# A change to a kernel

A Trainium2 kernel in raw Bass. Each change is traced through the code before it is run; then its result is given, and at the end why.

## The inputs

From the reference program:

~~~python
D_MODEL = 1024
BATCH = 1
SEQ = 512
DEPTH = 2
DEC_BATCH = 8
DEC_SEQ = 8
PAST_LEN = 2048
PAGE_SIZE = 128
HEAD_DIM = 64
MIX_WIDTH = D_MODEL
NSA_HEADS = 8
NSA_KV_HEADS = 2
NSA_GROUP = NSA_HEADS // NSA_KV_HEADS
NSA_WIDTH = NSA_HEADS * HEAD_DIM
KV_W = NSA_KV_HEADS * HEAD_DIM
CONV_CH = MIX_WIDTH - NSA_WIDTH
N_BRANCH = 3
CMP_BLOCK = 32
CMP_STRIDE = 16
CMP_HIDDEN = 128
SEL_BLOCK = 64
N_SELECT = 16
WINDOW = 512
CONV_WIDTH = 31
D_FF = 2816
FFN_CONV_WIDTH = 3
ROPE_THETA = 10000.0
EPS = 1e-6
Q_BLOCK = 128
GATE_COLS = NSA_HEADS * N_BRANCH
IN_COLS = NSA_WIDTH + 6 * KV_W + GATE_COLS + 2 * CONV_CH
kernel_name = "hymba_nsa_conformer_convffn_step"
~~~

The reference program's inputs, by name, type and shape:

~~~text
x_prompt: float32 [1, 512, 1024]
x_sample: float32 [8, 8, 1024]
cache_k_cmp: float32 [2, 160, 128, 2, 64]
cache_v_cmp: float32 [2, 160, 128, 2, 64]
cache_k_slc: float32 [2, 160, 128, 2, 64]
cache_v_slc: float32 [2, 160, 128, 2, 64]
state_k_win: float32 [2, 8, 512, 2, 64]
state_v_win: float32 [2, 8, 512, 2, 64]
state_conv: float32 [2, 8, 30, 512]
state_ffn_conv: float32 [2, 8, 2, 2816]
page_table: int32 [8, 16]
attn_norm: float32 [2, 1024]
w_in: float32 [2, 1024, 2328]
q_norm: float32 [2, 64]
k_norm: float32 [2, 3, 64]
kc_norm: float32 [2, 64]
cmp_pos: float32 [2, 32, 64]
cmp_w1_k: float32 [2, 2048, 128]
cmp_w2_k: float32 [2, 128, 64]
cmp_w1_v: float32 [2, 2048, 128]
cmp_w2_v: float32 [2, 128, 64]
conv_w: float32 [2, 31, 512]
conv_b: float32 [2, 512]
conv_ln_g: float32 [2, 512]
conv_ln_b: float32 [2, 512]
w_out: float32 [2, 1024, 1024]
ffn_norm: float32 [2, 1024]
w_up: float32 [2, 1024, 5632]
ffn_conv_w: float32 [2, 3, 2816]
ffn_conv_b: float32 [2, 2816]
w_down: float32 [2, 2816, 1024]
~~~

## The kernel

This version passes the check below. Parts that the changes do not touch are left out, as marked.

~~~python
from collections import defaultdict
from contextlib import ExitStack
import concourse.bass as bass
import numpy as np
from concourse import mybir
F32 = mybir.dt.float32
BF16 = mybir.dt.bfloat16
I32 = mybir.dt.int32
U32 = mybir.dt.uint32
ALU = mybir.AluOpType
ACT = mybir.ActivationFunctionType
X = mybir.AxisListType.X
ds = bass.ds
P = 128
DM, SEQ, DEPTH, DB, DS, PAST, PAGE = 1024, 512, 2, 8, 8, 2048, 128
HD, NH, NKV, G = 64, 8, 2, 4
CC = 512
DFF = 2816
WIN, CW, FW = 512, 31, 3
NSEL, SELB = 16, 64
CH = 128
EPS = 1e-6
SCALE = HD ** -0.5
NEG = -1e30
NS = DB * DS
NT = SEQ + NS
HN = NT // 2
KD = DM // P
CT = CC // P
FT = DFF // P
# ... lines 31 to 37 left out
CHUNK = 16
NPAIR = CHUNK // 2
NCS = (PAST - 32) // CHUNK + 1
NCP = (SEQ - 32) // CHUNK + 1
NBLK = PAST // SELB
NCAND = NBLK - 2
# ... lines 44 to 47 left out
FSEG = FW - 1 + DS
FS0 = FW - 1 + SEQ
FWD = FS0 + DB * FSEG
# ... lines 51 to 53 left out
def host_tables():
# ... lines 55 to 63 left out
    rope = np.ascontiguousarray(cs.transpose(1, 0, 2, 3)).reshape(P, 5 * 2 * half)
    q = np.arange(P)
    causal = np.zeros((P, SEQ), f)
    causal[:, SEQ - P:] = np.where(q[None, :] <= q[:, None], 0, NEG)
    cmpm = np.zeros((P, 4, NCP), f)
    seen = np.ones((P, 4), f)
# ... lines 70 to 75 left out
    winm = np.where(tok[None, :] > row[:, None], 0, NEG).astype(f)
    newm = np.where(np.arange(DS)[None, :] <= row[:, None], 0, NEG).astype(f)
    c0 = np.arange(NCS) * CHUNK
    s0 = np.arange(NBLK) * SELB
    ov = np.clip(np.minimum(c0[:, None] + 32, s0[None, :] + SELB) - np.maximum(c0[:, None], s0[None, :]), 0, 32)
    ov = (ov / f(32)).astype(f)[:, 1:1 + NCAND]
    ov = np.concatenate([ov, np.zeros((1, NCAND), f)], 0)
    lower = np.tile((np.arange(NCAND)[None, :] < np.arange(NCAND)[:, None]).astype(f).reshape(1, -1), (P, 1))
    rr = np.arange(P)
    grp = ((rr[:, None] // 32 == rr[None, :] // 32) & (rr[:, None] % DS == rr[None, :] % DS)).astype(f)
    sub = (np.arange(P) % (PAGE // CHUNK)).astype(f).reshape(P, 1)
# ... lines 87 to 91 left out
def host_layouts(a):
    f = np.float32
    x = np.concatenate([a["x_prompt"][0], a["x_sample"].reshape(NS, DM)], 0)
    xT = np.ascontiguousarray(x.T.reshape(KD, P, NT).transpose(1, 0, 2))
# ... lines 96 to 104 left out
    def cols(name, n):
# ... lines 106 to 129 left out
def build(nc, I, O):
    ctx = ExitStack()
    with ctx:
        def sb(name, shape, dt=F32):
            return ctx.enter_context(nc.sbuf_tensor(name, shape, dt))
        xT = sb("xT", [P, KD, NT])
        catT = sb("catT", [P, KD, NT])
        XC = sb("XC", [P, CT, XW])
        WR = sb("WR", [P, 4, KD, P])
        rA = sb("rA", [P, KD * NT])
        rB = sb("rB", [P, 2 * FT * P])
        rC = sb("rC", [P, FT * NT])
        rD = sb("rD", [P, 8192])
        ident = sb("ident", [P, P])
        ones = sb("ones", [P, P])
        causal = sb("causal", [P, SEQ])
        cmpm = sb("cmpm", [P, 4 * NCP])
        seen = sb("seen", [P, 4])
        winm = sb("winm", [P, WIN])
        newm = sb("newm", [P, DS])
        ov = sb("ov", [P, NCAND])
        lower = sb("lower", [P, NCAND * NCAND], BF16)
        grp = sb("grp", [P, P])
        rope = sb("rope", [P, 5 * HD])
        par = sb("par", [P, PARW])
        posb = sb("posb", [P, 2])
        MS = sb("MS", [P, 5 * 14])
        RS = sb("RS", [P, 5 * 14])
        KM = sb("KM", [P, 4])
        nhalf = sb("nhalf", [P, 14])
        KN = sb("KN", [P, P])
        QB = sb("QB", [P, DB, 64])
        GR = sb("GR", [P, NPR * 3])
        st = sb("st", [P, 48])
        MX = sb("MX", [P, P + 64])
# ... lines 165 to 170 stand in the diff
        ps = ctx.enter_context(nc.psum_tensor("ps", [P, 8, 512], F32))
        PV, FP = par[:, PV0:FP0], par[:, FP0:GN0]
        Gn, kcg, w2 = par[:, GN0:KG0], par[:, KG0:W20], par[:, W20:PARW]
        hT = rA[:, :].rearrange("p (k n) -> p k n", k=KD)
        WD = rB[:, :].rearrange("p (s n) -> p s n", s=2)
        Z = rC[:, 0:5 * QKVC].rearrange("p (t c) -> p t c", t=5)
        o = 5 * QKVC
        QT = rC[:, o:o + G * NT].rearrange("p (g n) -> p g n", g=G)
        o += G * NT
        KT = rC[:, o:o + 2 * NT].rearrange("p (b n) -> p b n", b=2)
        o += 2 * NT
# ... lines 182 to 190 left out
        wrf = WR[:, :, :, :].rearrange("p s k n -> p (s k n)")
        ZW = [[WD[:, 0, 0:KD * CHW], 0], [WD[:, 1, 0:KD * CHW], 0], [wrf[:, 0:KD * CHW], 0],
              [wrf[:, KD * CHW:KD * CHW * 3 // 2], catT[:, 0:3, :].rearrange("p k n -> p (k n)")[:, 0:KD * CHW // 2]]]
        kvc = [rB[:, 0:4096], wrf, rD[:, 0:4096]]
        actT = rC[:, :].rearrange("p (f n) -> p f n", f=FT)
        lowf = catT[:, 0:2, :].rearrange("p k n -> p (k n)")[:, 0:NCAND * NCAND]
# ... lines 197 to 204 left out
        S = rA[:, 0:2704]
# ... lines 206 to 214 left out
        nrs = rD[:, 1152:1728]
        gth = [rD[:, 2304 + 576 * i:2880 + 576 * i] for i in range(2)]
        GBf = [rD[:, 594 * i:594 * (i + 1)] for i in range(2)]
        gcf = [rD[:, 1188 + 594 * i:1782 + 594 * i] for i in range(2)]
        thf = [rD[:, 2376 + 594 * i:2970 + 594 * i] for i in range(2)]
        upf = [rD[:, 3564 + 576 * i:4140 + 576 * i] for i in range(2)]
        UH = [rD[:, 7160 + HN * i:7160 + HN * (i + 1)] for i in range(2)]
# ... lines 222 to 238 left out
        sh = {n: ctx.enter_context(nc.semaphore(n)) for n in names}
        def counter():
            seen_of = defaultdict(int)
            def count(name, k=1):
                seen_of[name] += k
                return sh[name], seen_of[name]
# ... lines 245 to 247 left out
        def halves(ap):
            return ap.rearrange("p (a n) -> p a n", a=2)
# ... lines 250 to 253 left out
        def _(sp):
            seen_of, count = counter()
            def ring(s, src):
                seen_of["unit_made"] += 1
                if seen_of["unit_made"] > 4:
                    sp.wait_ge(sh["unit_made"], seen_of["unit_made"] - 4)
                sp.dma_start(flat(WR[:, s]), src).then_inc(sh[f"wr_in{s}"], 16)
            def up_ring(l, n):
                s = (n + 4) % 6
                seen_of["unit_made"] += 1
                if n >= 2:
                    sp.wait_ge(sh["unit_made"], seen_of["unit_made"] - 6)
                sp.dma_start(flat(ring6[s]), I["w_up"][l, n]).then_inc(sh[f"wr_in{s}"], 16)
            def qkv(l, ch):
                sp.dma_start(WD[:, ch % 2, 0:KD * CHW], I["w_qkv"][l, ch]).then_inc(sh[f"wd_in{ch % 2}"], 16)
# ... lines 269 to 272 left out
            def fetch_cmp(l, b):
                at = rows_at(b)
                for g, page in enumerate(pages(b)):
                    sp.dma_start(kvc[at][:, 256 * g:256 * (g + 1)],
                                 I["kvc"][l, ds(page, 1)].rearrange("a p e -> (a p) e")).then_inc(sh[f"kv_in{at}"], 16)
            def fetch_window(l, p):
                for e in range(2):
                    sp.dma_start(KwT[p % 2][e], I["kwT"][l, 2 * p + e]).then_inc(sh[f"win_in{p % 2}"], 16)
                    sp.dma_start(vwin[p % 2][e], I["state_v_win"][l, 2 * p + e].rearrange("(p j) h d -> p (j h d)", j=4)).then_inc(sh[f"win_in{p % 2}"], 16)
# ... lines 282 to 287 left out
            def fetch_keys(l, p):
                for e in range(2):
                    for g, page in enumerate(pages(2 * p + e)):
                        sp.dma_start(ksT[e][:, P * g:P * (g + 1)],
                                     I["ksT"][l, ds(page, 1)].rearrange("a p e -> (a p) e")).then_inc(sh["ks_in"], 16)
            def down(l, m):
                sp.dma_start(WD[:, m % 2], I["w_down"][l, m]).then_inc(sh[f"wd_in{m % 2}"], 16)
            for i in range(4):
                sp.dma_start(xT[:, 2 * i:2 * i + 2, :], I["x"][:, 2 * i:2 * i + 2, :]).then_inc(sh[f"x_in{i}"], 16)
            sp.dma_start(pgs[:, :], I["page_table"].rearrange("b m -> (b m)").rearrange("(a n) -> a n", a=1)).then_inc(sh["pages_in"], 16)
            for l in range(DEPTH):
                for s in range(4):
                    ring(s, I["w_glu"][l, s])
                if l:
                    sp.wait_ge(*count("down_made", KD))
                for ch in range(2):
                    qkv(l, ch)
                if l:
                    sp.wait_ge(*count("ff_out", 16))
                sp.dma_start(rD[:, 4096:8192], I["w1"][l]).then_inc(sh["w1_in"], 16)
# ... lines 308 to 313 stand in the diff
                sp.wait_ge(*count("glu_done", CT))
                sp.dma_start(O["uc"][l], XC[:, :, SEQ:XW]).then_inc(sh["uc_out"], 16)
                sp.wait_ge(sh["pages_in"], 16)
                sp.wait_ge(*count("z_made", 20))
                fetch_cmp(l, 0)
                fetch_cmp(l, 1)
                sp.wait_ge(*count("conv_made", CT))
                sp.wait_ge(*count("uc_out", 16))
                if l + 1 < DEPTH:
                    sp.dma_start(XC[:, :, XS0:XW], I["hist"][l + 1].rearrange("p (c n) -> p c n", c=CT)).then_inc(sh["hist_in"], 16)
# ... lines 324 to 352 left out
                for s in range(4):
                    ring(s, I["w_out"][l, 4 + s])
                for n in range(2 * FT):
                    up_ring(l, n)
                sp.wait_ge(sh["unit_made"], seen_of["unit_made"])
                down(l, 1)
                if l + 1 < DEPTH:
                    sp.wait_ge(*count("act_done", FT))
                    sp.dma_start(par[:, :], I["par"][l + 1]).then_inc(sh["par_in"], 16)
# ... lines 362 to 364 left out
            for k in range(KD):
                sp.wait_ge(sh["x_upd"], (DEPTH * 2 - 1) * KD + k + 1)
                sp.dma_start(O["y"][:, k, :], xT[:, k, :]).then_inc(sh["y_out"], 16)
            sp.wait_ge(sh["y_out"], 16 * KD)
        @block.gpsimd
        def _(pool):
            seen_of, count = counter()
            pool.memset(ones[:, :], 1.0).then_inc(sh["const_ok"], 1)
# ... lines 373 to 380 stand in the diff
            def chunks(l, b):
                return idx[:, l * DB + b:l * DB + b + 1]
            def gather_values(l, p):
                for e in range(2):
                    gather(vsl[e], I["cache_v_slc"].rearrange("l n (c j) h d -> (l n c) (j h d)", j=CHUNK), chunks(l, 2 * p + e), "vs_in")
            def key_rsqrt(nb):
# ... lines 387 to 389 left out
            def layer(l):
# ... lines 391 to 401 left out
                for n, name in enumerate(order):
                    src = Z[0:NS, 4, KVB + n * P:KVB + (n + 1) * P]
                    dst = O["s_" + name][l] if n < 4 else O["s_" + name][l, :, WIN - DS:WIN]
                    pool.dma_start(dst.rearrange("b s h d -> b s (h d)"), src).then_inc(sh["kv_out"], 16)
# ... lines 406 to 409 left out
                        r0 = 64 * e + hg * DS
                        pool.dma_start(GR[r0:r0 + DS, :].rearrange("i (b r) -> i b r", b=NPR),
                                       gates_dram.rearrange("(b a i) (k r) -> i b a k r", a=2, i=DS, r=3)[:, :, e, hg, :]).then_inc(sh["gates_in"], 16)
                if l == 0:
                    for d, s in (("s_k_win", "state_k_win"), ("s_v_win", "state_v_win")):
                        pool.dma_start(O[d].rearrange("l b w h d -> (l b) (w h d)")[:, 0:(WIN - DS) * P],
# ... lines 416 to 421 stand in the diff
                        key_rsqrt(NCS)
                        key_rsqrt(NCS)
# ... lines 424 to 430 stand in the diff
                for f in range(FT):
                    pool.wait_ge(*count("gb_ready"))
                    gb = GBf[f % 2]
                    pool.tensor_copy(FS[:, f, 0:2], gb[:, FS0 - 2:FS0])
                    pool.tensor_copy(FS[:, f, 2:18].rearrange("p (b n) -> p b n", b=DB),
                                     gb[:, FS0:FWD].rearrange("p (b n) -> p b n", b=DB)[:, :, FSEG - 2:FSEG]).then_inc(sh["fs_saved"], 1)
                pool.wait_ge(sh["fs_saved"], (l + 1) * FT)
                pool.dma_start(O["ff"][l], flat(FS)).then_inc(sh["ff_out"], 16)
            for l in range(DEPTH):
                layer(l)
            pool.wait_ge(sh["ff_out"], 16 * DEPTH)
            pool.wait_ge(sh["bulk_out"], 32)
            pool.wait_ge(sh["uc_out"], 16 * DEPTH)
        @block.tensor
# ... lines 445 to 451 stand in the diff
                    ins = mm(ps[:, bank + hf, 0:HN], ones[:, :], bufs[k % 2][:, hf * HN:(hf + 1) * HN], start=k == 0, stop=k == n - 1)
                ins.then_inc(sh["sq_summed"], 1)
            def unit(w, rhs, bank, K=KD, each=None):
                for k in range(K):
                    if each:
                        pe.wait_ge(*count(each))
                    for hf in range(2):
                        ins = mm(ps[:, bank + hf, 0:HN], w[:, k * P:(k + 1) * P], rhs[:, k, hf * HN:(hf + 1) * HN],
                                 start=k == 0, stop=k == K - 1)
                return ins
# ... lines 462 to 472 stand in the diff
                    for ch in range(NCH):
                        if t == 0:
                            pe.wait_ge(*count(("wd_in0", "wd_in1", "zw_in2", "zw_in3")[ch], 32 if ch == 3 else 16))
                        if t >= 2:
                            pe.wait_ge(*count("z_kept"))
                        for k in range(KD):
                            w, at = (ZW[3][1], k - KD // 2) if ch == 3 and k >= KD // 2 else (ZW[ch][0], k)
                            ins = mm(ps[0:m, 4 * (t % 2) + ch, 0:CHW], hT[:, k, t * P:t * P + m], w[:, at * CHW:(at + 1) * CHW],
                                     start=k == 0, stop=k == KD - 1)
                        ins.then_inc(sh["z_made"], 1)
            def means(l):
                pe.wait_ge(*count("z_kept", 4))
                for c in range(CT):
                    pe.wait_ge(*count("conv_made"))
                    for hf in range(2):
                        ins = mm(ps[:, 5 + hf, 0:HN], ones[:, :], catT[:, CT + c, hf * HN:(hf + 1) * HN], start=c == 0, stop=c == CT - 1)
                ins.then_inc(sh["mu_made"], 1)
            def position_bias(l):
                pe.wait_ge(*count("w1_in", 16))
                for n in range(2):
                    for j in range(16):
                        ins = mm(ps[:, 7, n:n + 1], w1[n][:, j, :], PV[:, 152 + j:153 + j], start=j == 0, stop=j == 15)
# ... lines 495 to 526 left out
            def keys_T(nb):
                pe.wait_ge(*count("kn_made"))
                tr(ps[:, 6, P:P + nb], KN[0:nb, :], ident[0:nb, 0:nb]).then_inc(sh["kct_made"], 1)
# ... lines 530 to 556 left out
            def compress(l):
# ... lines 558 to 570 left out
                pe.wait_ge(*count("var_made"))
# ... lines 572 to 584 left out
            def prompt(l):
                def scores(v):
# ... lines 587 to 595 left out
                    mm(ps[:, 4, 0:2 * NCP], QT[:, g, t * P:(t + 1) * P], KcT[4][:, 0:2 * NCP], start=True, stop=True).then_inc(sh["sc_made"], 1)
                def next_bank():
                    seen_of["pt_kept"] += 1
                    if seen_of["pt_kept"] > 2:
                        pe.wait_ge(sh["pt_kept"], seen_of["pt_kept"] - 2)
                    return 6 + seen_of["pt_kept"] % 2
                def turn(v):
                    t, pb = v % 4, PB[v % 2]
                    for h in range(2):
                        pe.wait_ge(*count("p_ready"))
                        tiles = [(e, k) for e in range(2) for k in range(t + 1)]
                        for i in range(0, len(tiles), 4):
                            bank = next_bank()
# ... lines 609 to 611 left out
                    bank = next_bank()
# ... lines 613 to 615 left out
                def weigh(v):
                    t, pt = v % 4, PT[v % 2]
                    pe.wait_ge(sh["pt_kept"], seen_of["pt_kept"])
# ... lines 619 to 642 left out
            def decode(l):
# ... lines 644 to 650 left out
                for p in range(NPR):
# ... lines 652 to 680 left out
                    mm(ps[0:NCS, 5, 256:384], S[:, 2576:2576 + NCS], grp[:, :], start=True, stop=True).then_inc(sh["pct_made"], 1)
# ... lines 682 to 684 left out
                    mm(ps[:, 5, 384:384 + NCAND], PcT[0:NCS, :], ov[0:NCS, :], start=True, stop=True).then_inc(sh["imp_made"], 1)
# ... lines 686 to 720 left out
                    tr(ps[:, 1, 0:P], osb, ident[:, :]).then_inc(sh["ot_made"], 1)
                pe.wait_ge(sh["s_kept"], (l + 1) * NPR)
                pe.wait_ge(*count("conv_done", 4))
            def mix(l):
                for n in range(KD):
                    if n >= 3:
                        pe.wait_ge(*count("x_upd"))
                    ring_unit(n, catT, 2 * (n % 3)).then_inc(sh["unit_made"], 1)
# ... lines 729 to 732 left out
            def expand(l):
                def product(bank, w, h):
                    for k in range(4):
                        ins = mm(ps[:, bank, 0:HN], w[:, k, :], h[:, k, :], start=k == 0, stop=k == 3)
                    return ins
                def units(f):
                    return ring6[(2 * f + 4) % 6], ring6[(2 * f + 5) % 6]
                left, right = slice(0, HN), slice(HN, NT)
                def first(f):
# ... lines 742 to 776 stand in the diff
                pe.wait_ge(*count("p1_kept", 2))
                pe.wait_ge(*count("u_made"))
                pe.wait_ge(*count("c_taken"))
                pe.wait_ge(*count("fs_saved", FT))
            def contract(l):
                last = l == DEPTH - 1
                for m in range(KD):
# ... lines 784 to 786 left out
                    if m == 0:
                        for f in range(FT):
                            pe.wait_ge(*count("act_done"))
                            for hf in range(2):
                                ins = mm(ps[:, hf, 0:HN], WD[:, 0, f * P:(f + 1) * P], actT[:, f, hf * HN:(hf + 1) * HN],
                                         start=f == 0, stop=f == FT - 1)
                    else:
                        ins = unit(WD[:, m % 2], actT, 2 * (m % 2), FT)
# ... lines 795 to 802 left out
            for l in range(DEPTH):
                glu(l)
                if l == 0:
                    pe.wait_ge(sh["const_in"], 16 * 12)
# ... lines 807 to 812 left out
                expand(l)
                contract(l)
        @block.scalar
        def _(act):
            seen_of, count = counter()
            def copy(out, in_):
# ... lines 819 to 829 stand in the diff
                act.activation(buf[k % 2], src, ACT.Square).then_inc(sh["sq_made"], 1)
            def root(v):
                act.wait_ge(*count("var_made"))
                act.activation(v, v, ACT.Sqrt).then_inc(sh["std_made"], 1)
            def glu(l):
                for c in range(CT):
                    act.wait_ge(*count("unit_made", 2))
# ... lines 837 to 839 left out
                    act.activation(halves(gth[c % 2]), ps[:, b0:b0 + 2, 0:HN], ACT.Tanh, scale=0.5).then_inc(sh["glu_gate"], 1)
# ... lines 841 to 849 left out
            def z_kept(t, m):
                for ch in range(NCH):
                    act.wait_ge(*count("z_made"))
                    copy(Z[0:m, t, ch * CHW:(ch + 1) * CHW], ps[0:m, 4 * (t % 2) + ch, 0:CHW]).then_inc(sh["z_kept"], 1)
# ... lines 854 to 866 left out
            def turned_heads(t):
                m = TT[t][1]
                act.wait_ge(*count("tr_made"))
                copy(QT[:, :, t * P:t * P + m], ps[:, (2 * t) % 4, 0:G * m].rearrange("p (g n) -> p g n", g=G)).then_inc(sh["tr_kept"], 1)
                act.wait_ge(*count("tr_made"))
                copy(KT[:, :, t * P:t * P + m], ps[:, (2 * t + 1) % 4, 0:2 * m].rearrange("p (g n) -> p g n", g=2)).then_inc(sh["tr_kept"], 1)
# ... lines 873 to 889 left out
            def values_kept(nb, to, bank):
                act.wait_ge(*count("cmp_out"))
                copy(to[0:nb, :], ps[0:nb, bank, 0:P]).then_inc(sh["vct_kept"], 1)
            def keys_kept(nb, to):
                act.wait_ge(*count("kct_made"))
                copy(to[:, 0:nb], ps[:, 6, P:P + nb]).then_inc(sh["kct_kept"], 1)
            def compress(l):
# ... lines 897 to 900 left out
                copy(posb[:, :], ps[:, 7, 0:2]).then_inc(sh["posb_kept"], 1)
# ... lines 902 to 925 left out
                act.activation(KcT[4][:, 0:2 * NCP], ident[:, 0:2 * NCP], ACT.Copy, scale=0.0).then_inc(sh["kz_made"], 1)
# ... lines 927 to 929 left out
                copy(KcT[4][HD:P, NCP:2 * NCP], ps[HD:P, 6, P:P + NCP]).then_inc(sh["kct_kept"], 1)
# ... lines 931 to 933 left out
            def prompt(l):
# ... lines 935 to 943 left out
                def bank_kept(to, w):
# ... lines 945 to 947 left out
                    copy(to, ps[0:w, 6 + seen_of["pt_kept"] % 2, 0:k * P].rearrange("p (k n) -> p k n", n=P)).then_inc(sh["pt_kept"], 1)
# ... lines 949 to 952 left out
                def out_kept(v):
                    g, t = v // 4, v % 4
                    act.wait_ge(*count("o_made"))
                    copy(catT[:, g, t * P:(t + 1) * P], ps[:, 5, 0:P]).then_inc(sh["o_kept"], 1)
# ... lines 957 to 970 left out
                for c in range(CT):
# ... lines 972 to 974 left out
                    act.activation(thl[c % 2], catT[:, CT + c, :], ACT.Tanh, scale=0.5).then_inc(sh["ln_tanh"], 1)
                act.wait_ge(*count("conv_done", 2))
            def decode(l):
                for p in range(NPR):
# ... lines 979 to 986 left out
                    copy(PcT[0:NCS, :], ps[0:NCS, 5, 256:384]).then_inc(sh["pct_kept"], 1)
                    act.wait_ge(*count("stw_made"))
                    copy(PTS[1][:, 4:8, :], ps[:, 6, :].rearrange("p (k n) -> p k n", n=P)).then_inc(sh["stw_kept"], 1)
# ... lines 990 to 996 left out
                    for n in range(4):
                        act.wait_ge(*count("st_made"))
                        copy(PTS[n // 3][:, 4 * n % 12:4 * n % 12 + 4, :], ps[:, n, :].rearrange("p (k n) -> p k n", n=P)).then_inc(sh["st_kept"], 1)
                    act.wait_ge(*count("st_made"))
                    copy(PTS[1][0:DS, 8:10, :], ps[0:DS, 5, 0:2 * P].rearrange("p (k n) -> p k n", n=P))
                    copy(PTS[1][0:NCS, 10, :], ps[0:NCS, 5, 2 * P:3 * P]).then_inc(sh["st_kept"], 1)
# ... lines 1003 to 1011 left out
                    for h in range(2):
                        hp = slice(HD * h, HD * (h + 1))
                        ins = copy(catT[hp, 0:G, SEQ + 2 * p * DS:SEQ + 2 * (p + 1) * DS].rearrange("p g (e i) -> p e g i", e=2),
                                   ps[hp, 1, 0:P].rearrange("p (e h g i) -> p e h g i", e=2, h=2, g=G)[:, :, h])
                    ins.then_inc(sh["s_kept"], 1)
            def expand(l):
                act.wait_ge(*count("gb_zero"))
                act.wait_ge(*count("unit_made", KD))
                def kept(f):
                    act.wait_ge(*count("p1_made"))
                    if f >= 2:
                        act.wait_ge(*count("act_done"))
# ... lines 1024 to 1043 stand in the diff
            def x_updated(k):
                act.wait_ge(*count("x_upd"))
            squares(x_loaded)
            for l in range(DEPTH):
                glu(l)
                projected(l)
                compress(l)
# ... lines 1051 to 1056 left out
        @block.vector
        def _(dve):
            tt, ts, stt = dve.tensor_tensor, dve.tensor_scalar, dve.scalar_tensor_tensor
            seen_of, count = counter()
            def step(ins):
                ins.then_inc(sh["dve_step"], 1)
# ... lines 1063 to 1084 stand in the diff
                step(ts(gth[q], gth[q], 0.5, 0.5, ALU.mult, ALU.add))
                xc = XC[:, c, :]
                b0 = 4 * q
                tt(xc[:, CW - 1:CW - 1 + HN], gth[q][:, 0:HN], ps[:, b0, 0:HN], ALU.mult)
                tt(xc[:, CW - 1 + HN:XS0], gth[q][:, HN:SEQ], ps[:, b0 + 1, 0:SEQ - HN], ALU.mult)
                tt(xc[:, XS0:XW].rearrange("p (b n) -> p b n", b=DB)[:, :, CW - 1:XSEG],
                   gth[q][:, SEQ:NT].rearrange("p (b n) -> p b n", b=DB),
                   ps[:, b0 + 1, SEQ - HN:HN].rearrange("p (b n) -> p b n", b=DB), ALU.mult).then_inc(sh["glu_done"], 1)
            def taps(c, first, last):
                xc, yc = XC[:, c, :], catT[:, CT + c, :]
                xs = xc[:, XS0:XW].rearrange("p (b n) -> p b n", b=DB)
                ys = yc[:, SEQ:NT].rearrange("p (b n) -> p b n", b=DB)
                if first == 0:
                    dve.wait_ge(*count("glu_done"))
                for k in range(first, last):
                    w = PV[:, 16 + 34 * c + k:17 + 34 * c + k]
                    if k == 0:
                        bias = PV[:, 16 + 34 * c + CW:17 + 34 * c + CW]
                        ts(yc[:, 0:SEQ], xc[:, 0:SEQ], w, bias, ALU.mult, ALU.add)
                        ins = ts(ys, xs[:, :, 0:DS], w, bias, ALU.mult, ALU.add)
                    else:
                        stt(yc[:, 0:SEQ], xc[:, k:k + SEQ], w, yc[:, 0:SEQ], ALU.mult, ALU.add)
                        ins = stt(ys, xs[:, :, k:k + DS], w, ys, ALU.mult, ALU.add)
# ... lines 1108 to 1124 left out
            def head_means(t):
# ... lines 1126 to 1129 left out
                ts(ms, ms, 1.0 / HD, EPS, ALU.mult, ALU.add).then_inc(sh["head_ms"], 1)
# ... lines 1131 to 1164 left out
            def ln_centre():
                dve.wait_ge(*count("mu_made"))
                step(ts(halves(lnmu), ps[:, 5:7, 0:HN], 1.0 / CC, None, ALU.mult))
                for c in range(CT):
                    tt(catT[:, CT + c, :], catT[:, CT + c, :], lnmu, ALU.subtract).then_inc(sh["mu_taken"], 1)
            def ln_var():
                dve.wait_ge(*count("sq_summed", CT))
                ts(halves(lnrs), ps[:, 5:7, 0:HN], 1.0 / CC, EPS, ALU.mult, ALU.add).then_inc(sh["var_made"], 1)
            def ln_scale():
                for c in range(CT):
                    y = catT[:, CT + c, :]
                    step(tt(y, y, lnrs, ALU.mult))
                    ts(y, y, PV[:, 16 + 34 * c + 32:16 + 34 * c + 33], PV[:, 16 + 34 * c + 33:16 + 34 * c + 34], ALU.mult, ALU.add).then_inc(sh["ln_made"], 1)
            def gelu_in(n, nb, s):
# ... lines 1179 to 1182 left out
                stt(g, g, 1.0, x, ALU.add, ALU.mult).then_inc(sh["cmp_in"], 1)
                dve.wait_ge(*count("cmp_in"))
                ts(x, x, 0.5, None, ALU.mult).then_inc(sh["cmp_half"], 1)
            def gelu_out(n, nb, s):
# ... lines 1187 to 1189 left out
                stt(g, g, 1.0, x, ALU.add, ALU.mult).then_inc(sh["cmp_g"], 1)
            def key_means(nb):
                dve.wait_ge(*count("kn_sq"))
                step(dve.tensor_reduce(KM[0:nb, 0:2], KN[0:nb, :].rearrange("p (h d) -> p h d", h=2), X, ALU.add))
                ts(KM[0:nb, 0:2], KM[0:nb, 0:2], 1.0 / HD, EPS, ALU.mult, ALU.add).then_inc(sh["kn_ms"], 1)
# ... lines 1195 to 1202 left out
            def compress(l):
# ... lines 1204 to 1213 left out
                dve.wait_ge(*count("std_made"))
# ... lines 1215 to 1236 left out
            def prompt(l):
                def mask(v, h):
# ... lines 1239 to 1250 left out
                    ts(st[:, c + 3:c + 6], st[:, c:c + 3], -SCALE, None, ALU.mult).then_inc(sh["masked"], 1)
# ... lines 1252 to 1277 left out
            def decode(l):
# ... lines 1279 to 1290 left out
                for p in range(NPR):
# ... lines 1292 to 1299 left out
                    ts(s[:, 1:2], s[:, 0:1], -SCALE, None, ALU.mult).then_inc(sh["cmp_max"], 1)
                    step(dve.tensor_reduce(s[:, 13:14], s[:, 9:11], X, ALU.max))
                    ts(s[:, 15:16], s[:, 13:14], -SCALE, None, ALU.mult).then_inc(sh["w_masked"], 1)
# ... lines 1303 to 1305 left out
                    ts(sc, sc, s[:, 3:4], None, ALU.mult).then_inc(sh["pc_ready"], 1)
# ... lines 1307 to 1330 left out
                    ts(s[:, 14:15], s[:, 12:13], -SCALE, None, ALU.mult).then_inc(sh["s_masked"], 1)
# ... lines 1332 to 1339 left out
                    step(ts(s[:, 16:18], s[:, 16:18], 1e-30, None, ALU.max))
                    step(dve.reciprocal(s[:, 16:18], s[:, 16:18]))
# ... lines 1342 to 1348 left out
                    dve.wait_ge(*count("pv_done"))
                    step(ts(osb, ps[:, 0, 0:P], s[:, 16:17], None, ALU.mult))
                    step(stt(osb, ps[:, 0, P:2 * P], s[:, 17:18], osb, ALU.mult, ALU.add))
                    stt(osb, ps[:, 0, 2 * P:3 * P], GR[:, p * 3:p * 3 + 1], osb, ALU.mult, ALU.add).then_inc(sh["o_ready"], 1)
            def mix(l):
                dve.wait_ge(*count("unit_made", 2 * CT))
# ... lines 1355 to 1368 stand in the diff
                step(tt(w[:, 0], wu[:, 0:4], wu[:, 4:8], ALU.add))
                tt(w[:, 2], wg[:, 0:4], wu[:, 0:4], ALU.subtract)
                step(tt(w[:, 1], w[:, 0], wg[:, 0:4], ALU.subtract))
                tt(S4[f % 3], wg[:, 4:8], w[:, 1], ALU.subtract).then_inc(sh["ws_made"], 1)
            def input_sums():
                a11, a21 = hT[:, 0:4, 0:HN], hT[:, 4:8, 0:HN]
                a12, a22 = hT[:, 0:4, HN:NT], hT[:, 4:8, HN:NT]
                dve.wait_ge(sh["h_made"], seen_of["h_made"])
                tt(HS[:, 0], a12, a11, ALU.subtract).then_inc(sh["t_made"], 1)
                tt(HS[:, 2], a22, a12, ALU.subtract).then_inc(sh["t_made"], 1)
                dve.wait_ge(*count("t_made", 2))
                tt(HS[:, 1], a22, HS[:, 0], ALU.subtract).then_inc(sh["t_made"], 1)
                dve.wait_ge(*count("t_made"))
                tt(HS[:, 3], a21, HS[:, 1], ALU.subtract).then_inc(sh["t_made"], 1)
                count("t_made")
            def combine(l, f):
                q = f % 2
                up, gb = upf[q], GBf[q]
                dve.wait_ge(*count("p1_kept"))
                dve.wait_ge(*count("first_made"))
                step(tt(UV, UH[q], ps[:, 1, 0:HN], ALU.add))
                if f >= 2:
                    dve.wait_ge(sh["fs_saved"], FT * l + f - 1)
                tt(gb[:, FW - 1 + HN:FS0], UV[:, 0:SEQ - HN], ps[:, 2, 0:SEQ - HN], ALU.add)
                tt(gb[:, FS0:FWD].rearrange("p (b n) -> p b n", b=DB)[:, :, FW - 1:FSEG],
                   UV[:, SEQ - HN:HN].rearrange("p (b n) -> p b n", b=DB),
                   ps[:, 2, SEQ - HN:HN].rearrange("p (b n) -> p b n", b=DB), ALU.add)
# ... lines 1396 to 1418 stand in the diff
                    step(stt(gc, gb[:, 1:1 + FO_W], w[1], gc, ALU.mult, ALU.add))
                    stt(gc, gb[:, 2:2 + FO_W], w[2], gc, ALU.mult, ALU.add).then_inc(sh["gc_done"], 1)
                    dve.wait_ge(*count("ff_tanh"))
                    step(stt(th, th, 1.0, gc, ALU.add, ALU.mult))
                    af = actT[:, f, :]
                    stt(af[:, 0:SEQ], th[:, 0:SEQ], 0.5, up[:, 0:SEQ], ALU.mult, ALU.mult)
# ... lines 1425 to 1447 stand in the diff
                contract(l)
PK, SK, SW = (DEPTH, 1, SEQ, NKV, HD), (DEPTH, DB, DS, NKV, HD), (DEPTH, DB, WIN, NKV, HD)
OUTS = [("y", (P, KD, NT)), ("p_k_cmp", PK), ("p_v_cmp", PK), ("p_k_slc", PK),
        ("p_v_slc", PK), ("p_k_win", PK), ("p_v_win", PK), ("uc", (DEPTH, P, CT, XW - SEQ)), ("ff", (DEPTH, P, FT * 18)),
        ("s_k_cmp", SK), ("s_v_cmp", SK), ("s_k_slc", SK), ("s_v_slc", SK),
        ("s_k_win", SW), ("s_v_win", SW)]
def kernel(**inputs):
# ... lines 1455 to 1457 left out
    arrays, I, O = {}, {}, {}
    laid = host_layouts({n: np.asarray(a) for n, a in inputs.items()})
    laid["chunk_pages"] = np.repeat(laid["page_table"], PAGE // CHUNK, 1).T
    for name, a in list(host_tables().items()) + list(laid.items()):
        a = np.ascontiguousarray(a)
        arrays["in_" + name] = a
        I[name] = nc.dram_tensor("in_" + name, a.shape, mybir.dt.from_np(a.dtype), kind="ExternalInput").ap()
    for name, shape in OUTS:
        O[name] = nc.dram_tensor("out_" + name, shape, F32, kind="ExternalOutput").ap()
    build(nc, I, O)
    r = run_bass_kernel_spmd(nc, [arrays], core_ids=[0])
    o = {name: r.results[0]["out_" + name] for name, _ in OUTS}
    y = o["y"].transpose(2, 1, 0).reshape(NT, DM)
    uc = o["uc"].transpose(0, 3, 2, 1).reshape(DEPTH, XW - SEQ, CC)
    ff = o["ff"].reshape(DEPTH, P, FT, 18).transpose(0, 3, 2, 1).reshape(DEPTH, 18, DFF)
# ... lines 1473 to 1478 left out
~~~

## The check

Each version is built for the chip and then run in the instruction-level simulator with its race detector on. The run must end, and the outputs must be finite and agree with the reference within bounds. A version can fail by a data race, a semaphore race, a deadlock, NaN or inf, wrong values, a read of memory that it has not written, or a refusal by the build. The simulator fills memory that was never written with NaN and refuses most reads of bytes that still belong to an earlier tile. The race detector takes semaphore waits and drains, with what follows from them, as order. Queue order serves between TensorE's matmuls and transposes, except in the row-tile case below; on another engine it does not order a compute instruction's write after an earlier compute instruction's read, whatever the distance. It also counts as data races, when nothing orders them, two engines on one PSUM bank and 32-partition quadrant, reads included; two matmuls from different row tiles of one tiling mode into one bank and quadrant; and two Pool instructions in which different Q7 cores both read or both write the same 16 partitions, the cores being counted from each operand's start partition. A wait on an engine's compute instruction covers its earlier compute instructions. Most reads of SBUF or PSUM bytes last written under another tensor's name are refused, padding included.

## Change 1, to the kernel above

~~~diff
--- before.py
+++ after.py
@@ -165,6 +165,7 @@
         impv = sb("impv", [P, 2 * NCAND])
         pgi = sb("pgi", [P, DB], I32)
         sub = sb("sub", [P, 1])
+        unity = sb("unity", [P, 8])
         idx = sb("idx", [P, DEPTH * DB], I32)
         pgs = sb("pgs", [1, DB * 16], I32)
         PcT = sb("PcT", [P, P])
@@ -308,6 +309,8 @@
                 for s in range(4):
                     ring(s, I["w_glu"][l, 4 + s])
                 sp.wait_ge(sh["unit_made"], seen_of["unit_made"])
+                if l == 0:
+                    sp.wait_ge(sh["idx_made"], 3)
                 sp.dma_start(ZW[2][0], I["w_qkv"][l, 2]).then_inc(sh["zw_in2"], 16)
                 for i in range(2):
                     sp.dma_start(ZW[3][i], I["w_qkv"][l, 3, :, i * KD * CHW // 2:(i + 1) * KD * CHW // 2]).then_inc(sh["zw_in3"], 16)
@@ -373,8 +376,13 @@
             pool.memset(nhalf[:, :], -0.5).then_inc(sh["const_ok"], 1)
             pool.memset(flat(QB[:, :, :]), 0.0).then_inc(sh["const_ok"], 1)
             pool.memset(XC[:, :, 0:CW - 1], 0.0).then_inc(sh["const_ok"], 1)
-            pool.wait_ge(sh["const_ok"], 4)
-            pool.wait_ge(sh["idx_made"], 3)
+            pool.memset(unity[:, :], 1.0).then_inc(sh["const_ok"], 1)
+            pool.wait_ge(sh["const_ok"], 5)
+            pool.dma_start(lowf, I["c_lower"]).then_inc(sh["const_in"], 16)
+            pool.dma_start(pgi[:, :], I["chunk_pages"]).then_inc(sh["const_in"], 16)
+            for dst, name in ((ident, "c_ident"), (rope, "c_rope"), (causal, "c_causal"), (cmpm, "c_cmpm"),
+                              (seen, "c_seen"), (winm, "c_winm"), (newm, "c_newm"), (ov, "c_ov"), (sub, "c_sub"), (grp, "c_grp")):
+                pool.dma_start(dst[:, :], I[name]).then_inc(sh["const_in"], 16)
             def gather(dst, src, col, sem):
                 off = bass.IndirectOffsetOnAxis(ap=col, axis=0)
                 pool.indirect_dma_start(dst, None, src, off).then_inc(sh[sem], 16)
@@ -416,6 +424,8 @@
                                        I[s].rearrange("l b w h d -> (l b) (w h d)")[:, DS * P:WIN * P]).then_inc(sh["bulk_out"], 16)
                 pool.wait_ge(*count("kv_out", 16 * 12))
                 pool.wait_ge(*count("o_kept", 16))
+                if l == 0:
+                    pool.wait_ge(sh["idx_made"], 3)
                 gather_values(l, 0)
                 for p in range(NPR):
                     if p + 1 < NPR:
@@ -424,7 +434,7 @@
                     pool.wait_ge(*count("pv_done"))
                     if p + 1 < NPR:
                         gather_values(l, p + 1)
-                pool.wait_ge(*count("h_made", 2 * KD))
+                pool.wait_ge(*count("h_made", 4 * KD))
                 for i in range(2):
                     ins = pool.memset(GBf[i][:, 0:FW - 1], 0.0)
                 ins.then_inc(sh["gb_zero"], 1)
@@ -445,7 +455,7 @@
         def _(pe):
             mm, tr = pe.matmul, pe.transpose
             seen_of, count = counter()
-            pe.wait_ge(sh["const_ok"], 4)
+            pe.wait_ge(sh["const_ok"], 5)
             def square_sum(k, bank, bufs, n):
                 pe.wait_ge(*count("sq_made"))
                 for hf in range(2):
@@ -462,11 +472,24 @@
             def ring_unit(n, rhs, bank, each=None):
                 pe.wait_ge(*count(f"wr_in{n % 4}", 16))
                 return unit(flat(WR[:, n % 4]), rhs, bank, each=each)
+            def half_unit(w, bank, hf, each=None):
+                for k in range(KD):
+                    if each:
+                        pe.wait_ge(*count(each))
+                    ins = mm(ps[:, bank, 0:HN], w[:, k, :], hT[:, k, hf * HN:(hf + 1) * HN], start=k == 0, stop=k == KD - 1)
+                return ins
             def glu(l):
-                for n in range(2 * CT):
+                for hf in range(2):
+                    for n in range(2):
+                        if hf == 0:
+                            pe.wait_ge(*count(f"wr_in{n}", 16))
+                        ins = half_unit(WR[:, n], 2 * n + hf, hf, None if n else "h_made")
+                        if hf:
+                            ins.then_inc(sh["unit_made"], 1)
+                for n in range(2, 2 * CT):
                     if n % 2 == 0 and n >= 4:
                         pe.wait_ge(*count("glu_done"))
-                    ring_unit(n, hT, 2 * (n % 4), "h_made" if n == 0 else None).then_inc(sh["unit_made"], 1)
+                    ring_unit(n, hT, 2 * (n % 4)).then_inc(sh["unit_made"], 1)
                 pe.wait_ge(*count("glu_done", 2))
             def project(l):
                 for t, m in TT:
@@ -742,35 +765,40 @@
                     wg, wu = units(f)
                     for s in ((2 * f + 4) % 6, (2 * f + 5) % 6):
                         pe.wait_ge(*count(f"wr_in{s}", 16))
-                    if f >= 2:
+                    if f == 2:
+                        pe.wait_ge(*count("c_taken"))
+                    if f >= 3:
                         pe.wait_ge(*count("p1_kept"))
-                    if f == 0:
-                        pe.wait_ge(*count("h_made", 4))
                     product(7 * (f % 2), wg[:, 0:4], hT[:, 0:4, left]).then_inc(sh["p1_made"], 1)
                     pe.wait_ge(*count("ws_made"))
-                    if f == 0:
-                        pe.wait_ge(*count("t_made"))
-                    else:
-                        pe.wait_ge(*count("u_made"))
+                    pe.wait_ge(*count("t_made" if f == 1 else "u_made"))
                     product(2, WS[f % 2][:, 0], HS[:, 0])
-                    if f == 0:
+                    if f == 1:
                         pe.wait_ge(*count("t_made"))
                     product(3, WS[f % 2][:, 2], HS[:, 2])
-                    if f == 0:
+                    if f == 1:
                         pe.wait_ge(*count("t_made"))
                     product(1, WS[f % 2][:, 1], HS[:, 1]).then_inc(sh["first_made"], 1)
                 def rest(f):
                     wg, wu = units(f)
-                    if f:
+                    if f > 1:
                         pe.wait_ge(*count("c_taken"))
                     product(4, wg[:, 4:8], hT[:, 4:8, left])
                     product(5, S4[f % 3], hT[:, 4:8, right])
-                    if f == 0:
+                    if f == 1:
                         pe.wait_ge(*count("t_made"))
-                        pe.wait_ge(*count("h_made", 4))
                     product(6, wu[:, 4:8], HS[:, 3]).then_inc(sh["unit_made"], 2)
-                first(0)
-                for f in range(FT):
+                def plain():
+                    wg, wu = units(0)
+                    for s in (4, 5):
+                        pe.wait_ge(*count(f"wr_in{s}", 16))
+                    half_unit(wg, 4, 0, "h_made")
+                    half_unit(wu, 6, 0)
+                    half_unit(wg, 5, 1, "h_made")
+                    half_unit(wu, 0, 1).then_inc(sh["unit_made"], 2)
+                plain()
+                first(1)
+                for f in range(1, FT):
                     if f + 1 < FT:
                         first(f + 1)
                     rest(f)
@@ -819,11 +847,12 @@
                 return act.activation(out, in_, ACT.Copy)
             act.dma_start(par[:, :], I["par"][0]).then_inc(sh["par_in"], 16)
             act.dma_start(XC[:, :, XS0:XW], I["hist"][0].rearrange("p (c n) -> p c n", c=CT)).then_inc(sh["hist_in"], 16)
-            for dst, name in ((ident, "c_ident"), (rope, "c_rope"), (causal, "c_causal"), (cmpm, "c_cmpm"),
-                              (seen, "c_seen"), (winm, "c_winm"), (newm, "c_newm"), (ov, "c_ov"), (sub, "c_sub"), (grp, "c_grp")):
-                act.dma_start(dst[:, :], I[name]).then_inc(sh["const_in"], 16)
-            act.dma_start(lowf, I["c_lower"]).then_inc(sh["const_in"], 16)
-            act.dma_start(pgi[:, :], I["chunk_pages"]).then_inc(sh["const_in"], 16)
+            act.wait_ge(sh["const_ok"], 5)
+            touched = iter(range(1, 8))
+            def touch():
+                at = next(touched)
+                act.activation(unity[:, at:at + 1], unity[:, 0:1], ACT.Sqrt)
+            touch()
             def square(k, buf, src):
                 if k >= 2:
                     act.wait_ge(*count("sq_summed"))
@@ -1024,20 +1053,30 @@
                     copy(UH[f % 2], ps[:, 7 * (f % 2), 0:HN]).then_inc(sh["p1_kept"], 1)
                     seg = GBf[f % 2][:, FS0:FWD].rearrange("p (b n) -> p b n", b=DB)
                     copy(seg[:, :, 0:FW - 1], FP[:, f * 20 + 4:f * 20 + 20].rearrange("p (b n) -> p b n", b=DB)).then_inc(sh["g1_ready"], 1)
-                kept(0)
+                act.wait_ge(*count("unit_made", 2))
+                gb = GBf[0]
+                seg = gb[:, FS0:FWD].rearrange("p (b n) -> p b n", b=DB)
+                copy(gb[:, FW - 1:FW - 1 + HN], ps[:, 4, 0:HN])
+                copy(gb[:, FW - 1 + HN:FS0], ps[:, 5, 0:SEQ - HN])
+                copy(seg[:, :, 0:FW - 1], FP[:, 4:20].rearrange("p (b n) -> p b n", b=DB))
+                copy(seg[:, :, FW - 1:FSEG], ps[:, 5, SEQ - HN:HN].rearrange("p (b n) -> p b n", b=DB))
+                copy(upf[0][:, 0:HN], ps[:, 6, 0:HN])
+                copy(upf[0][:, HN:NT], ps[:, 0, 0:HN]).then_inc(sh["g1_ready"], 1)
                 for f in range(FT):
                     if f + 1 < FT:
                         kept(f + 1)
                     act.wait_ge(*count("gc_done"))
                     act.activation(thf[f % 2][:, 0:FO_W], gcf[f % 2][:, 0:FO_W], ACT.Tanh, scale=0.5).then_inc(sh["ff_tanh"], 1)
-                seen_of["unit_made"] += 2 * FT
+                seen_of["unit_made"] += 2 * FT - 2
                 act.wait_ge(*count("act_done", 2))
             def squares(ready):
+                touch()
                 for k in range(KD):
                     ready(k)
                     square(k, sq2, xT[:, k, :])
                 act.wait_ge(*count("sq_summed", 2))
-                root(nrs)
+                for hf in range(2):
+                    root(nrs[:, hf * HN:(hf + 1) * HN])
             def x_loaded(k):
                 if k % 2 == 0:
                     act.wait_ge(*count(f"x_in{k // 2}", 16))
@@ -1063,22 +1102,24 @@
                 dve.wait_ge(*count("dve_step"))
             def setup():
                 dve.wait_ge(sh["const_in"], 16 * 12)
-                dve.wait_ge(sh["const_ok"], 4)
+                dve.wait_ge(sh["const_ok"], 5)
                 ts(idx[:, 0:DB], pgi[:, :], float(PAGE // CHUNK), sub[:, 0:1], ALU.mult, ALU.add).then_inc(sh["setup"], 1)
                 dve.memset(MX[:, P:P + 32], 0.0).then_inc(sh["idx_made"], 1)
                 dve.tensor_copy(lower[:, :], lowf).then_inc(sh["idx_made"], 1)
                 dve.wait_ge(sh["setup"], 1)
                 ts(idx[:, DB:2 * DB], idx[:, 0:DB], float(NPOOL * PAGE // CHUNK), None, ALU.add).then_inc(sh["idx_made"], 1)
-            def rstd(bank, width, out):
-                ts(halves(out), ps[:, bank:bank + 2, 0:HN], 1.0 / width, EPS, ALU.mult, ALU.add).then_inc(sh["var_made"], 1)
-                dve.wait_ge(*count("std_made"))
-                step(dve.reciprocal(out, out))
             def norm(which):
                 dve.wait_ge(*count("sq_summed", KD))
-                rstd(6, DM, nrs)
-                for k in range(KD):
-                    stt(hT[:, k, :], xT[:, k, :], PV[:, 8 * which + k:8 * which + k + 1], nrs, ALU.mult, ALU.mult).then_inc(sh["h_made"], 1)
-                count("h_made", KD)
+                for hf in range(2):
+                    ts(nrs[:, hf * HN:(hf + 1) * HN], ps[:, 6 + hf, 0:HN], 1.0 / DM, EPS, ALU.mult, ALU.add).then_inc(sh["var_made"], 1)
+                for hf in range(2):
+                    cols = slice(hf * HN, (hf + 1) * HN)
+                    dve.wait_ge(*count("std_made"))
+                    step(dve.reciprocal(nrs[:, cols], nrs[:, cols]))
+                    for k in range(KD):
+                        stt(hT[:, k, cols], xT[:, k, cols], PV[:, 8 * which + k:8 * which + k + 1], nrs[:, cols], ALU.mult, ALU.mult).then_inc(sh["h_made"], 1)
+                count("h_made", 2 * KD)
+                count("var_made", 2)
             def glu(c):
                 dve.wait_ge(*count("glu_gate"))
                 q = c % 2
@@ -1355,14 +1396,21 @@
                 for s in range(4):
                     count(f"wr_in{s}", 16 * (2 * CT + KD) // 4)
                 for n in range(KD):
-                    dve.wait_ge(*count("unit_made"))
+                    count("unit_made")
+                    if n < KD - 1:
+                        dve.wait_ge(sh["unit_made"], seen_of["unit_made"])
+                    else:
+                        for s in (4, 5):
+                            count(f"wr_in{s}", 16)
+                        weight_sums(1)
+                        dve.wait_ge(sh["unit_made"], seen_of["unit_made"])
                     xm = halves(xT[:, n, :])
                     b0 = 2 * (n % 3)
                     tt(xm, xm, ps[:, b0:b0 + 2, 0:HN], ALU.add).then_inc(sh["x_upd"], 1)
             def weight_sums(f):
                 wg, wu = ring6[(2 * f + 4) % 6], ring6[(2 * f + 5) % 6]
                 w = WS[f % 2]
-                if f >= 2:
+                if f >= 3:
                     dve.wait_ge(sh["first_made"], seen_of["first_made"] - 1)
                 for s in ((2 * f + 4) % 6, (2 * f + 5) % 6):
                     dve.wait_ge(*count(f"wr_in{s}", 16))
@@ -1396,23 +1444,27 @@
                 step(tt(up[:, 0:HN], UV, ps[:, 3, 0:HN], ALU.add))
                 tt(up[:, HN:NT], up[:, 0:HN], ps[:, 2, 0:HN], ALU.add).then_inc(sh["u_made"], 1)
             def expand(l):
-                combine(l, 0)
+                weight_sums(2)
                 for f in range(FT):
                     q = f % 2
                     gb = GBf[q]
-                    if f + 1 < FT:
+                    if f and f + 1 < FT:
                         combine(l, f + 1)
-                    if f + 2 < FT:
+                    if f and f + 2 < FT:
                         weight_sums(f + 2)
                     dve.wait_ge(*count("unit_made", 2))
-                    seg = gb[:, FS0:FWD].rearrange("p (b n) -> p b n", b=DB)[:, :, FW - 1:FSEG]
-                    tt(upf[q][:, 0:HN], upf[q][:, 0:HN], ps[:, 6, 0:HN], ALU.add)
-                    tt(gb[:, FW - 1:FW - 1 + HN], UH[q], ps[:, 4, 0:HN], ALU.add)
-                    tt(gb[:, FW - 1 + HN:FS0], gb[:, FW - 1 + HN:FS0], ps[:, 5, 0:SEQ - HN], ALU.add)
-                    tt(seg, seg, ps[:, 5, SEQ - HN:HN].rearrange("p (b n) -> p b n", b=DB), ALU.add).then_inc(sh["gb_ready"], 1)
-                    dve.wait_ge(*count("gb_ready"))
+                    dve.wait_ge(*count("g1_ready"))
+                    if f:
+                        seg = gb[:, FS0:FWD].rearrange("p (b n) -> p b n", b=DB)[:, :, FW - 1:FSEG]
+                        tt(upf[q][:, 0:HN], upf[q][:, 0:HN], ps[:, 6, 0:HN], ALU.add)
+                        tt(gb[:, FW - 1:FW - 1 + HN], UH[q], ps[:, 4, 0:HN], ALU.add)
+                        tt(gb[:, FW - 1 + HN:FS0], gb[:, FW - 1 + HN:FS0], ps[:, 5, 0:SEQ - HN], ALU.add)
+                        tt(seg, seg, ps[:, 5, SEQ - HN:HN].rearrange("p (b n) -> p b n", b=DB), ALU.add).then_inc(sh["gb_ready"], 1)
+                        dve.wait_ge(*count("gb_ready"))
+                    else:
+                        dve.sem_inc(sh["gb_ready"], 1)
+                        count("gb_ready")
                     dve.sem_inc(sh["c_taken"], 1)
-                    dve.wait_ge(*count("g1_ready"))
                     gc, th, up = gcf[q][:, 0:FO_W], thf[q][:, 0:FO_W], upf[q]
                     w = [FP[:, f * 20 + k:f * 20 + k + 1] for k in range(4)]
                     step(ts(gc, gb[:, 0:FO_W], w[0], w[3], ALU.mult, ALU.add))
@@ -1425,23 +1477,24 @@
                     seg = thf[q][:, FS0:FWD].rearrange("p (b n) -> p b n", b=DB)[:, :, 0:DS]
                     stt(af[:, SEQ:NT].rearrange("p (b n) -> p b n", b=DB), seg, 0.5,
                         up[:, SEQ:NT].rearrange("p (b n) -> p b n", b=DB), ALU.mult, ALU.mult).then_inc(sh["act_done"], 1)
+                    if f == 0:
+                        combine(l, 1)
             def contract(l):
                 for m in range(KD):
                     dve.wait_ge(*count("down_made"))
                     xm = halves(xT[:, m, :])
                     b0 = 2 * (m % 2)
                     tt(xm, xm, ps[:, b0:b0 + 2, 0:HN], ALU.add).then_inc(sh["x_upd"], 1)
-            setup()
             for l in range(DEPTH):
                 dve.wait_ge(*count("par_in", 16))
                 norm(0)
+                if l == 0:
+                    setup()
                 glu_and_taps(l)
                 compress(l)
                 prompt(l)
                 decode(l)
                 mix(l)
-                weight_sums(0)
-                weight_sums(1)
                 norm(1)
                 input_sums()
                 expand(l)
~~~

### Trace

1. The diff, hunk by hunk.
- New SBUF tensor `unity` [P, 8], 32 bytes per partition.
- SP waits `idx_made` 3 before filling `ZW[2]` and `ZW[3]` in layer 0.
- Pool adds a fifth memset, takes over the 12 constant DMAs, and loses its early `idx_made` wait.
- That wait returns before `gather_values(l, 0)`; Pool's `h_made` count becomes 4*KD.
- PE: `const_ok` 5; `half_unit`; glu units 0 and 1 split by halves.
- PE expand: `plain()` handles f=0 in banks 4, 6, 5, 0; `first`/`rest` start at f=1.
- ACT: `touch()`, f=0 copied straight out, `root` by halves.
- DVE: `norm` by halves, `setup` after `norm(0)`, `weight_sums(1)` inside `mix`, `weight_sums(2)` at the start of `expand`, `combine(l, 1)` after f=0.

2. Constants. `const_ok` gets ones, nhalf, QB, XC, unity: five, and every printed wait says 5. `const_in` gets 2 + 10 = 12 DMAs, and waiters ask for 16*12, the full sum. The destinations keep their names and dtypes; `lowf` is F32 and DVE casts it into BF16 `lower` with `tensor_copy`. Pool-issued plain copies into SBUF are legal.

3. Does anything overwrite `lowf` before the later `setup` reads it? `ZW[3][1]` is `catT[:, 0:3]`, the same bytes. The new `sp.wait_ge(sh["idx_made"], 3)` comes after three DVE increments, the copy among them. `taps` writes catT rows 4 to 7, later on DVE. A cycle? `setup` needs only `const_in` and `const_ok`, neither behind SP. Closed.

4. `idx` on Pool: `chunks` is used in `gather_values`, and the first such call follows the re-placed wait. Layer 1 inherits it.

5. `touch()`: `range(1, 8)` gives seven columns. One call at the start, one per `squares`. There are at most 1 + 2*2 calls of `squares`, so at most six. Column 0 is read after `const_ok` 5, and each output column is distinct. No exhaustion and no unwritten read.

6. `norm`. DVE writes nrs halves from banks 6 and 7, `var_made` +1 each. ACT `root` counts 1 then 2, each `std_made` +1. DVE waits 1, does the reciprocal with `step`, then eight `h_made`; then the second half. Total 16 per norm, 32 per layer, which equals Pool's 4*KD. `input_sums` waits for `seen_of["h_made"]`, raised by 16, so all of hT is there.

7. Does doubling `var_made` break PE's `pe.wait_ge(*count("var_made"))` in compress? Printed PE code counts one per layer. The old totals at that wait were already above it (1 from `norm(0)` in layer 0, 4 in layer 1 against 2), so on the printed lines that wait ordered nothing before and orders nothing now. Any hidden PE adjustment is left out. ACT counts every root it runs. DVE's added count feeds no printed wait.

8. glu on PE. hf 0: unit 0 to bank 0, unit 1 to bank 2; hf 1: banks 1 and 3. Eight `h_made` waits per half under n=0 make 16; unit 1 follows them. `unit_made` comes at hf 1 for n=0 then n=1, so ACT's `unit_made` 2 covers all four banks. `wr_in0`, `wr_in1` are counted once here, again at n=4, 5. Banks 6 and 7 (unit 3) were read by DVE before any `h_made`.

9. `mix`, last trip n=7. DVE counts `unit_made`, counts 16 on `wr_in4`, `wr_in5` (f=0 has no sums), and runs `weight_sums(1)`, which waits for `wr_in0`, `wr_in1`. Those are up loads n=2, 3. With M the total after mix, `up_ring` waits M+n-5: M-3 and M-2, i.e. mix units 4 and 5 done. PE unit 7 needs five `x_upd` of this mix; DVE has given seven. No cycle.

10. Do the bytes of `WS[1]` and `S4[1]` meet something PE still reads in unit 7, namely catT or ring slot 3? The views are in left-out lines. This cannot be closed on the page; it is the one access that moved ahead of its old wait.

11. `plain()`. Waits `wr_in4`, `wr_in5`; eight `h_made` for the left, eight for the right. Banks 4, 5 and 0 held mix results and bank 6 square sums, all read by DVE before `h_made`. ACT waits `gb_zero`, `unit_made` KD, then 2, and reads banks 4, 5, 6, 0. PE's `first(1)` meanwhile writes 7, 2, 3, 1. No shared bank. Shapes: 290:514 takes 224 columns, and the 64 left make 8 by 8.

12. Is bank 0 or 4 to 6 rewritten under those ACT reads? `first(2)` writes bank 0 after `c_taken` 1. DVE raises it after `dve.wait_ge(*count("g1_ready"))`, which is ACT's last copy. `rest(1)` has no wait of its own, but PE has passed that same wait in `first(2)`, just before it. `rest(2)` takes `c_taken` 2.

13. Counts. `c_taken`: 1 + 20 + 1 = 22. `p1_kept` on PE: f=3..21 is 19, plus 2 = 21, and ACT makes 21. `first(3)` waits 1, the read of bank 7 by `kept(1)`. `u_made`: 20 + 1 = 21 combines. `t_made`: HS 0, 2, 1, 3 against thresholds 1, 2, 3, 4. `ws_made`: 21 each side. ACT `unit_made`: 2 + (2*FT - 2). ACT `act_done`: 20 + 2. `g1_ready`: 22 both ways.

14. Reuse of WS. `weight_sums(3)` runs after `combine(2)`, seen 2, so it waits for 1, `first(1)`. `weight_sums(2)` writes `WS[0]`, which no `first` of this layer has read yet; in layer 1 the last `first` to read it was `first(20)`, a layer ago, already waited for. `S4[1]` at f=4 follows the DVE wait for `rest(1)`. Ring slot 4 refill (n=6) waits M+1, met only by plain's +2.

15. Can the first trips deadlock? DVE f=0 needs plain and ACT's copies; ACT needs Pool's `gb_zero`, which needs only h_made 32 and earlier decode. Then `gc_done` leads ACT through `kept(1)`, whose `p1_made` comes from `first(1)`. `combine(1)` finds `p1_kept` and `first_made`. `first(2)` has `c_taken` 1, `ws_made` 2, `u_made` 1. The last trip, f=21, has no combine and drains.

16. `dve.sem_inc(sh["gb_ready"], 1)` at f=0: Pool waits 1 and reads GBf[0], written by ACT. DVE passed `g1_ready` first, so the order is transitive. Only DVE raises `gb_ready`, in sequence. The `gb[:, 0:2]` zeros reach DVE through ACT's `gb_zero` wait. `combine(2)` rewrites gb after `fs_saved` 1.

17. Weighing. Every printed count, bank and order closes. The riskiest new access is ACT reading banks 4, 5, 6, 0 for f=0, closed by `if f == 2: pe.wait_ge(*count("c_taken"))`. The remaining doubts are the unseen place of `WS[1]` and any unseen `var_made` count on PE. The forecast is a pass.

Verdict before the run: it passes the check (chance of passing: 77 in 100).

### Result

The version passed the check. It also gave the right result on a Trainium2 chip.

## Why change 1 passed

A near version failed with a data race:

~~~text
PsumBankConflict: PSUM bank conflict (core 0): PE WRITE(ps) and the earlier Activation READ(ps) both use PSUM bank 0, partitions 0-31, and nothing orders them: the earlier instruction is Activation instruction #373 and engine PE is only synchronized with Activation instructions through #367.
Prior Instruction I-12049 : ACT Activation out=[dt.float32@rD_set+3852:[[8192, 128], [1, 288]]] in=[dt.float32@ps_set:[[4096, 128], [1, 288]], 0, 1, 0] func=ActivationFunctionType.Copy  update:S[g1_ready]++1
[cut]
~~~

From that version to this one:

~~~diff
--- before.py
+++ after.py
@@ -766,4 +766,6 @@
                     for s in ((2 * f + 4) % 6, (2 * f + 5) % 6):
                         pe.wait_ge(*count(f"wr_in{s}", 16))
+                    if f == 2:
+                        pe.wait_ge(*count("c_taken"))
                     if f >= 3:
                         pe.wait_ge(*count("p1_kept"))
@@ -780,5 +782,6 @@
                 def rest(f):
                     wg, wu = units(f)
-                    pe.wait_ge(*count("c_taken"))
+                    if f > 1:
+                        pe.wait_ge(*count("c_taken"))
                     product(4, wg[:, 4:8], hT[:, 4:8, left])
                     product(5, S4[f % 3], hT[:, 4:8, right])
~~~

The tightest spot is PSUM bank 0. `plain()` ends with `half_unit(wu, 0, 1)`, and ACT's last copy for f=0, `copy(upf[0][:, HN:NT], ps[:, 0, 0:HN]).then_inc(sh["g1_ready"], 1)`, reads that bank. PE writes it next in `first(2)`, as `7 * (f % 2)` is 0. The loop runs `first(2)` before `rest(1)`.

In the near version every `rest(f)` waited for `c_taken` and `first(2)` did not, so the first such wait came too late. The message names this pair: a PE write against an ACT read of 288 columns at the start of `ps`, written to rD+3852 (3564 + 288, the second half of `upf[0]`) with `g1_ready` as its update. PE was ordered only through ACT #367; the read is #373.

Here `if f == 2: pe.wait_ge(*count("c_taken"))` stands ahead of that write. DVE raises `c_taken` only after `dve.wait_ge(*count("g1_ready"))`, which follows the copy. `if f > 1` in `rest` keeps the total at 1 + 20 + 1 = 22; `rest(1)` is covered by the wait that PE has already passed.

The deciding rule, two engines on one bank and quadrant, reads included, comes from the check and the message; the Trainium skill's PSUM page calls it a hardware error. The near version on a chip: not run.

The trace in hindsight. The forecast was right. Step 12 decided it, naming the bank, the reader and the line; step 13 counted `c_taken` to 22.

- Step 3, "`setup` needs only `const_in` and `const_ok`": it also waits for semaphore `setup` 1 and stands behind `norm(0)`, which needs `sq_summed` and `std_made`. The x loads come earlier on SP, so still no cycle.
- Step 7, "already above it": in layer 0 the old total of 1 only equals the printed count of 1, which still meets the wait.
- Step 10, "the one access that moved ahead of its old wait": `weight_sums(2)` also lost its `first_made` wait (`f >= 3`); step 14 closes it.
- Step 12, "`rest(1)` has no wait of its own": it waits `t_made` before bank 6; it has none for `c_taken`.
- Step 15, "`gc_done` leads ACT through `kept(1)`": ACT runs `kept(1)` before it waits for `gc_done` of f=0; as `kept(1)` needs only `p1_made` from `first(1)`, there is still no deadlock.

Steps 5, 7 and 10 leaned on left-out lines. The pass settles, for the simulator, the place of `WS[1]` and the `var_made` counts.

To carry over. When a first trip is peeled out of a pipelined loop and uses PSUM banks of its own, find the earliest later matmul in issue order that rewrites each bank, and check that a wait covering the peeled trip's reader stands before that matmul, not merely in a later stage.
